# A change to a kernel

A Trainium2 kernel in raw Bass. Each change is traced through the code before it is run; then its result is given, and at the end why.

## The inputs

From the reference program:

~~~python
D_MODEL = 1024
BATCH = 1
SEQ = 512
DEPTH = 1
D_RNN = D_MODEL
RNN_BLOCKS = 16
RNN_BLOCK_W = D_RNN // RNN_BLOCKS
CONV_W = 4
LRU_C = 8.0
HEAD_DIM = 64
N_Q_HEADS = D_MODEL // HEAD_DIM
N_KV_HEADS = 4
GQA_GROUP = N_Q_HEADS // N_KV_HEADS
WINDOW = 128
ATTN_BLOCK = WINDOW
ROPE_THETA = 10000.0
Q_W = N_Q_HEADS * HEAD_DIM
KV_W = N_KV_HEADS * HEAD_DIM
D_FF = 4 * D_MODEL
PLE_DIM = 256
NORM_EPS = 1e-6
IN_WIDTHS = [D_RNN, D_RNN, Q_W, KV_W, KV_W, D_MODEL, D_MODEL]
IN_TOTAL = int(sum(IN_WIDTHS))
SPLIT_IDX = [int(v) for v in np.cumsum(IN_WIDTHS)[:-1]]
DEPTH_2 = 2
ROPE_THETA_2 = 500000.0
MAX_POS_OFFSET = 4096
A_HEAD_DIM = 64
A_HEADS = D_MODEL // (2 * A_HEAD_DIM)
A_ROT = A_HEAD_DIM // 4
A_PATTERNS = ((128, 1), (512, 4), (2048, 16))
B_HEADS = D_MODEL // 128
B_Q_LORA = 3 * D_MODEL // 8
B_KV_LORA = D_MODEL // 4
B_NOPE = 64
B_ROPE = 32
B_V = 64
C_HEAD_DIM = 64
C_HEADS = D_MODEL // (2 * C_HEAD_DIM)
C_ROT = C_HEAD_DIM // 4
CONV_WIDTH = 3
Q_BLOCK = 128
def setup_inputs(seed=0):
    out = dict(first_inputs(seed))
    for name, value in second_inputs(seed + 1).items():
        if name != "x":
            out[name + "_2"] = value
    return out
def setup_inputs(seed=0):
    import zlib
    import numpy as np
    out = dict(_drawn_inputs(seed))
    spreads = {}
    factors = {'g_mix': 8.0,
     'conv_b': 3.671,
     'b_rg': 8.0,
     'b_ig': 8.0,
     'q_gain': 8.0,
     'k_gain': 8.0,
     'sinks': 25.058,
     'g_mlp': 3.841,
     'g_ple': 64.0,
     'ab_q_norm_2': 44.296,
     'ab_w_q_up_2': 4.503,
     'ab_kv_norm_2': 64.0,
     'c_subln_2': 26.367,
     'ffn_conv_b_2': 8.0}
    for name, (base, spread) in spreads.items():
        noise = np.random.default_rng([zlib.crc32(name.encode()), seed]).standard_normal(out[name].shape)
        drawn = base * np.exp(spread * noise) if base else spread * noise
        out[name] = __import__('jax').numpy.asarray(drawn.astype(out[name].dtype))
    for name, factor in factors.items():
        out[name] = (out[name] * factor).astype(out[name].dtype)
    return out
~~~

## The kernel

This version passes the check below. Parts that the changes do not touch are left out, as marked.

~~~python
import math
from contextlib import ExitStack
from dataclasses import dataclass
import numpy as np
import concourse.bass as bass
from concourse import mybir
ALU = mybir.AluOpType
ACT = mybir.ActivationFunctionType
AX = mybir.AxisListType
F32 = mybir.dt.float32
F32R = mybir.dt.float32r
I32 = mybir.dt.int32
P = 128
S = 512
D = 1024
KT = D // P
HD = 64
# ... lines 18 to 21 left out
PLE_KT = 2
# ... lines 23 to 70 left out
    def up(self, sem, *key, by=1):
        self.count[sem] += by
        if not self.writing:
            assert key not in self.value, key
            self.value[key] = (sem, self.count[sem])
            self.chunk_at[key] = self.chunk
        assert self.value[key] == (sem, self.count[sem]), key
        return self.sems[sem], by
    def at(self, *key):
        while key in self.alias:
# ... lines 81 to 86 left out
        for key in keys:
# ... lines 88 to 92 left out
    def then_inc(self, sem, by):
        return self
# ... lines 95 to 100 left out
    def activation(self, *a, **k):
        return self
# ... lines 103 to 106 left out
    def scalar_tensor_tensor(self, *a, **k):
        return self
# ... lines 109 to 122 left out
    def dma_start(self, *a, **k):
        return self
class Plan:
# ... lines 126 to 130 left out
    def add(self, kind, *key, **fields):
        self.steps.append(Step(kind, key, **fields))
    def take(self, home, *events):
        before = self.free.get(home, ())
        self.free[home] = events
        return before
# ... lines 137 to 144 left out
    def this_bank(self, b, *events):
        assert not self.bank_open[b]
        self.uses += 1
        self.bank_used[b] = self.uses
        return self.take(("bank", b), *events)
    def later(self, products, fn):
        self.due.append([products, fn])
# ... lines 152 to 154 left out
    def products(self, jobs, op, kts, operand, offset=0):
# ... lines 156 to 158 left out
        for i, kt in enumerate(kts):
            for job, (tag, name, nt, (b, before)) in enumerate(jobs):
                last = i == len(kts) - 1
# ... lines 162 to 185 left out
    def split(self, op, i, home, src, after, free, hi="act", lo="pool", rows=slice(0, P)):
        before = self.take(home, *free)
        self.add("split", op, i, buf=home, tmp=src, before=before, before_tmp=after, arg=(hi, lo, rows))
# ... lines 189 to 208 left out
def make_plan():
# ... lines 210 to 214 left out
    qk = [("qk", i) for i in range(4)]
    pt = [("pt", i) for i in range(3)]
    X = [("x", i) for i in range(8)]
    class Moment:
# ... lines 219 to 221 left out
        def square(self, src, after, tmps):
# ... lines 223 to 227 left out
            else:
                tmp = p.next_of(*tmps)
                before = p.take(tmp, ("accum", self.norm, k))
                p.add("square", self.norm, k, buf=tmp, tmp=src, before=before, before_tmp=after)
                p.add("accum", self.norm, k, buf=self.parts[i], tmp=tmp, before=self.ready[i],
                      before_tmp=(("square", self.norm, k),), arg=("dve", "pool")[i])
# ... lines 234 to 237 left out
        def root(self, got, scale, eps, per_head=False, out=None, frees=(), over=1, step=None):
# ... lines 239 to 242 left out
            p.add("root", self.norm, bank=b, buf=out or self.parts[0], tmp=self.parts[0], before=p.take(out, *frees) if out else (),
                  before_tmp=p.take(step, ("rstd", self.norm)) if step else (), arg=(scale, eps, over, step))
    def rms_norm(norm, dst, x_event, pair_free, rstd_free):
        mom = Moment(norm, [t[4], t[5]])
        def tile(k):
            tmp = p.next_of("norm_t", t[0:2])
# ... lines 249 to 257 left out
    def add_to_x(stage, n, b, tag, scale=1.0):
# ... lines 259 to 262 left out
    norm_tile, norm_square, norm_finish = rms_norm("mix", a, lambda k: ("load", f"x{k}"), mix_free, (("gate_a_in", 7),))
# ... lines 264 to 269 left out
    def rotate(key, src, src_after, dst_op, dst_i, dst_home, dst_free, matrix, s0, s1, first_bank=(0, 2)):
        b, before = p.bank(*first_bank, ("rot_sin", *key))
        p.add("rotate", *key, bank=b, buf=(src, s0, s1), before=src_after, before_bank=before,
              before_tmp=p.take(s0, ("rot_add", *key)) + p.take(s1, ("hi", dst_op, dst_i), ("lo", dst_op, dst_i)),
# ... lines 274 to 276 left out
    def head_values(key, src, src_after, parts, free):
        b, before = p.bank(0, 2, ("v_lo", *key, len(parts) - 1))
        p.add("head_values", *key, bank=b, buf=src, before=src_after, before_bank=before, arg=parts,
              before_tmp=sum((p.take(("vv", k), *free(k)) for k, _ in parts), ()))
        p.free[src] = p.free.get(src, ()) + (("v_turned", *key),)
    def qkv_first(g):
# ... lines 283 to 288 left out
        for kind, j in [("k", 0)] + [("q", j) for j in range(4)] + [("v", 0)]:
# ... lines 290 to 304 left out
            def norm(mom=mom, s=s, kind=kind, j=j, head=head):
                got = (2, p.this_bank(2, ("rstd" if kind == "k" else "log", mom.norm)))
                mom.root(got, 1.0 / HD, RMS_EPS, per_head=True, frees=(("head_scaled", *head),), step=m[5] if kind == "k" else None)
                def scale():
                    p.add("head_scale", *head, buf=s, tmp=mom.parts[0], before=(("rstd", mom.norm),))
                def turn():
                    dst = ("k1", g, qk[g % 2]) if kind == "k" else ("q", 4 * g + j, h[4 * g + j])
# ... lines 312 to 331 left out
    def window_values(g, i):
# ... lines 333 to 335 left out
        for step in range(width + 2):
            if step < width:
# ... lines 338 to 340 left out
                dst = p.next_of("pt", pt)
                p.split("pt1", key, dst, ("bank", b), (("turned1", *key),), (("pv1", *key),), lo="dve")
                moved.append(dst)
            if step >= 2:
                cb = step - 2
                before = p.this_bank(7, ("att_lo", g, n)) if par == 0 and cb == 0 else ()
                p.add("pv1", g, i, cb, buf=moved[cb], before_bank=before, first=par == 0 and cb == 0,
                      last=par == 1 and cb == width - 1)
# ... lines 349 to 452 left out
    norm_tile, norm_square, norm_finish = rms_norm("mlp", h, lambda k: ("x", "mix", k), (("tile", "w_up", 31),),
                                                   (("relu", 31),))
    def add_mixed(n, b):
        add_to_x("mix", n, b, "w_out")
        norm_tile(n)
# ... lines 458 to 474 stand in the diff
    for grp in range(n_grp):
        def squared_relu(j, b, grp=grp):
            s, u = p.next_of("ffn", t[0:4]), grp * KT + j
            p.add("relu", u, n=u, bank=b, buf=s, before=p.take(s, ("hi", f"up{grp}", j), ("lo", f"up{grp}", j)))
            p.split(f"up{grp}", j, a[j], s, (("relu2", u),), (("tile", f"w_down{grp}", 7),), lo="dve")
# ... lines 480 to 491 left out
    def project_p(layer, n_from, n_to):
        for n in range(n_from, n_to):
            got = p.bank(0, 6, ("ple_p", layer, n))
            tag = f"w_ple_proj{layer}"
            yield from p.products([(tag, tag, n, got)], f"p{layer}", list(range(PLE_KT)), qk[0:2])
            p.add("ple_p", layer, n, n=n, bank=got[0], buf=m[n], before=p.take(m[n], ("ple_mul", layer, n)))
            yield
    def embed(layer, src_op, src, dst_op, dst, dst_free, scaled):
        def gate(n, b):
            g = p.next_of("ple", t[0:2])
            p.add("ple", layer, n, n=n, bank=b, buf=g, before=p.take(g, ("x", f"ple{layer}", n)),
                  before_tmp=p.take(X[n]) + (p.x_now[n],), arg=scaled)
            p.x_now[n] = ("x", f"ple{layer}", n)
            if dst is not None:
                p.split(dst_op, n, dst[n], X[n], (("x", f"ple{layer}", n),), dst_free, lo="dve" if n % 2 else "pool")
                p.free[X[n]] = (("hi", dst_op, n), ("lo", dst_op, n))
# ... lines 508 to 514 stand in the diff
    embed(0, "ple", h, "ab", a, (("tile", "ab_latent", 5),), True)
    p.add("logs")
    def softmax_map(unit, q, k, rows, probs, turned, mask=False, second=False):
        waiting = None
        for qt in range(4):
            b = p.next_of("scores", [2, 3, 4])
            before = p.this_bank(b, ("masked" if mask else "exp", unit, qt))
# ... lines 522 to 533 left out
    def times_values(unit, units, probs, vv, first, last, room, bank_free):
        moved = []
        for ct in range(8):
            if ct < 4:
# ... lines 538 to 540 left out
                dst = room[ct]
                p.split("pt", key, dst, ("bank", b), (("turned", unit, ct),), (("pv", unit, ct),), lo="dve")
                moved.append(dst)
            else:
                c = ct - 4
                before = p.this_bank(7, *bank_free) if c == 0 and first else ()
                p.add("pv", unit, c, n=c, buf=moved[c], tmp=vv, before_bank=before, first=first and c == 0,
                      last=last and c == 3)
# ... lines 549 to 554 left out
        for kind in ("q", "k", "v"):
# ... lines 556 to 636 left out
    def latent_softmax(hh):
        return softmax_map(8 + hh, ("lat_q", hh, qk[2 * (hh % 2)]), ("lat_k", hh, qk[2 * (hh % 2) + 1]), slice(0, B_DIM),
# ... lines 639 to 646 left out
    for slot in range(n_ab + 3):
# ... lines 648 to 652 left out
        elif slot == n_a:
            p.flush()
            p.free["cos", 0], p.free["sin", 0] = (("rot_cos", "ab_", 3, "k"),), (("rot_sin", "ab_", 3, "k"),)
            rotary_tables("b", "freq_b", "sign_b", ("cos", 0), m[6], ("rstd", 0))
            p.add("logs")
            part, steps = latents(), latent_steps
        elif slot < n_a + 1 + B_HEADS:
            part, steps = qkv_latent(slot - n_a - 1), 2 * head_steps
            if slot == n_a + 1:
# ... lines 662 to 670 stand in the diff
        soft, vals = slot - 2, slot - 3
        softmax = None if not 0 <= soft < n_ab else mixture_softmax(soft) if soft < n_a else latent_softmax(soft - n_a)
        values = None if not 0 <= vals < n_ab else mixture_values(vals)
        weave((part, steps), (softmax, 4), (values, 12 if slot == n_ab + 2 else 8, 0.05))
        def values_of(i):
            return (("pv", i, 3),)
        if slot % 2 == 1 and slot < n_a:
            p.later(2, lambda u=slot // 2: head_values(("ab", 2 * u), m[6 + u % 2], (("turn_in", "ab_", u, "v"),), [(0, slice(0, HD))],
                                                       lambda k: values_of(2 * u)))
        if slot % 2 == 0 and 2 <= slot < n_a:
            p.later(2, lambda u=slot // 2 - 1: head_values(("ab", 2 * u + 1), m[6 + u % 2], (("turn_in", "ab_", u, "v"),), [(1, slice(HD, P))],
                                                           lambda k: values_of(2 * u + 1)))
        if slot == n_a:
            head_values(("ab", 7), m[7], (("turn_in", "ab_", 3, "v"),), [(1, slice(HD, P))], lambda k: values_of(7))
        if n_a < slot <= n_a + B_HEADS:
            j = slot - n_a - 1
            p.later(1, lambda j=j: head_values(("ab", 8 + j), m[2 + j % 2], (("kv_up_in", j),), [(j % 2, slice(HD, P))],
                                               lambda k: values_of(8 + j)))
    class TokenSums:
        def __init__(self, ln):
            self.ln, self.x = ln, []
        def tile(self, n, made):
# ... lines 693 to 698 left out
            p.add("ln_square", ln, n, n=n, buf=home, before=p.take(home, read), before_tmp=(made,))
            if n == 0:
                p.free[X[n]] = (("ln_square", ln, 0), ("x_sum", ln, 1))
            elif n < KT - 1:
                p.add("x_sum", ln, n, n=n, buf=t[0], before=p.take(t[0], ("totals", ln)) if n == 1 else (("x_sum", ln, n - 1),),
                      before_tmp=(self.x[0], made) if n == 1 else (made,))
                p.free[X[n]] = (("ln_square", ln, n), ("x_sum", ln, n))
            else:
                p.free[X[n]] = (("ln_square", ln, n), ("totals", ln))
                self.last = home
            if n > 1:
                p.add("square_sum", ln, n - 1, n=n - 1, buf=t[1], tmp=self.before)
# ... lines 711 to 717 stand in the diff
        filler = [(n, p.bank(0, 6, ("ple_p", layer, n))) for n in range(n_from, n_from + KT // 2)]
        def project(i):
            n, got = filler[i]
            run(p.products([(tag, tag, n, got)], f"p{layer}", list(range(PLE_KT)), qk[0:2]))
# ... lines 722 to 745 stand in the diff
            p.x_now[k] = ("x", ln, k)
            p.free[X[k]] = ()
# ... lines 748 to 754 stand in the diff
                p.add("logs")
            sums.tile(n, ("x", stage, n))
        for _, _, n, (b, _) in first:
            add(n, b)
# ... lines 759 to 761 left out
        layer_norm(ln, sums, layer + 1, 0, dst_op, dst, dst_free)
    def conv_ffn(layer, op, src, hidden, out_op, meanwhile=lambda: None):
        gate, up, down, stage = f"ffn_gate{layer}", f"ffn_up{layer}", f"ffn_down{layer}", f"ffn{layer}"
        def hidden_tile(grp, j, ft, b, up_bank):
# ... lines 766 to 769 left out
            p.split(f"hid{layer}{grp}", j, hidden[j], s, (("ffn_mul", layer, ft),), (("tile", f"{down}.{grp}", 7),), lo="dve")
        sums = TokenSums(f"ln_ffn{layer}")
        for grp, g0 in enumerate(range(0, FT2, KT)):
# ... lines 773 to 790 left out
            def add_down(n, b, grp=grp, g0=g0, final=final, step=step):
                add_to_x(step, n, b, f"{down}.{grp}", ALPHA if g0 == 0 else 1.0)
                if final:
                    if n == KT - 3:
                        p.add("logs")
                    sums.tile(n, ("x", step, n))
            p.outputs([(f"{down}.{grp}", down, n) for n in range(KT)], f"hid{layer}{grp}", list(range(g0, g0 + n_j)), hidden, add_down,
                      lambda n, step=step: (("x", step, n),))
            if g0 == 0:
                meanwhile()
# ... lines 801 to 812 stand in the diff
        b, before = p.bank(0, 2, ("lo", "c_vals", hh))
        p.add("turn_v", hh, n=hh, bank=b, buf=m[2], before_bank=before, before=(("turn_in", "c_", hh, "v"),))
        p.free[m[2]] = (("v_turned", "c", hh),)
        p.split("c_vals", hh, ("vv", hh % 2), ("bank", b), (("v_turned", "c", hh),), (("pv", ("c", hh), 3),), lo="dve")
    def diff_softmax(hh):
        q, k = ("c_q", hh, qk[2 * (hh % 2)]), ("c_k", hh, qk[2 * (hh % 2) + 1])
        probs = t[4 * (hh % 2):4 * (hh % 2) + 4]
        waiting = None
        for qt in range(4):
            banks, homes = [], []
            for c in range(2):
                unit = ("c", hh, c)
                b = p.next_of("scores", [2, 3, 4])
                banks.append((b, p.this_bank(b, ("exp", unit, qt))))
                home = probs[qt] if c == 0 else p.next_of("second", m[6:8])
                free = p.take(home, ("turned", ("c", hh), 3)) if c == 0 else p.take(home, ("probs", unit, qt))
                homes.append((home, free))
            p.add("scores2", hh, qt, n=qt, bank=banks[0][0], before_bank=banks[0][1], before=banks[1][1], arg=(q, k, banks[1][0]))
            for c in range(2):
                p.add("softmax", ("c", hh, c), qt, i=p.stat((("c", hh, c), qt)), bank=banks[c][0], buf=homes[c][0], before=homes[c][1])
            def normalise(qt=qt, homes=homes):
                for c in range(2):
                    unit = ("c", hh, c)
                    p.add("probs", unit, qt, n=qt, i=p.stat((unit, qt)), buf=(homes[c][0], probs[qt]), arg=c == 1)
# ... lines 837 to 842 left out
    def diff_values(hh):
# ... lines 844 to 849 left out
        def norm():
            mom.root(p.bank(5, 7, ("log", mom.norm)), 1.0 / P, LN_EPS, frees=(("sub_scaled", hh),))
            def scale():
                p.add("sub_scale", hh, n=hh, buf=m[4], tmp=m[5], before=(("rstd", mom.norm),))
                p.split("c_att", hh, a[hh], m[4], (("sub_scaled", hh),), (("tile", "c_w_out", 7),))
                p.free[m[4]] = (("hi", "c_att", hh), ("lo", "c_att", hh))
            p.later(5, scale)
        p.later(2, norm)
        yield
    for slot in range(C_HEADS + 2):
        if slot < C_HEADS:
# ... lines 861 to 869 stand in the diff
            steps = (KT - 1) * (ahead_1 + ahead_2) - KT
        weave((part, steps),
              (diff_softmax(slot - 1) if 0 <= slot - 1 < C_HEADS else None, 5),
              (diff_values(slot - 2) if 0 <= slot - 2 < C_HEADS else None, 14 if slot == C_HEADS + 1 else 9))
        if slot < C_HEADS:
            p.later(2, lambda hh=slot: diff_values_split(hh))
# ... lines 876 to 885 left out
def program(nc, ctx, dram, n_chunks):
    sb = lambda name, shape, dt=F32: ctx.enter_context(nc.sbuf_tensor(name, shape, dt))
# ... lines 888 to 890 left out
    x_sb = sb("x_resid", [P, KT, S])
# ... lines 892 to 905 left out
    psum = [ctx.enter_context(nc.psum_tensor(f"bank{i}", [P, S], F32)) for i in range(8)]
    ident, ones, ones_head, swap_half, swap_rot = (mats[:, i, :] for i in range(len(MATS)))
    SWAPS = {"swap_half": swap_half, "swap_rot": swap_rot}
    cos_t, sin_t, rstd = cos_sb[:, :], sin_sb[:, :], rstd_sb[:, :]
# ... lines 910 to 917 left out
    def col(name, i=0):
        return vec[:, VEC_AT[name] + i:VEC_AT[name] + i + 1]
# ... lines 920 to 923 left out
    def ap(home):
        name, i = home
        if name == "bank":
            return psum[i][:, :]
        tile = {"t": t_sb, "m": m_sb, "x": x_sb}.get(name)
        if tile is not None:
            return tile[:, i, :]
        return {"cos": cos_t, "sin": sin_t, "rstd": rstd}[name]
# ... lines 932 to 935 left out
        hi, lo = {"a": (a_hi, a_lo), "h": (h_hi, h_lo), "qk": (qk_hi, qk_lo), "pt": (pt_hi, pt_lo)}[name]
# ... lines 937 to 940 left out
    for name in ("mm_done", "act_rounded", "act_value", "w_rounded_act", "w_rounded_dve", "dve_rest", "dve_value",
# ... lines 942 to 944 left out
        events.sems[name] = ctx.enter_context(nc.semaphore(name))
    up = events.up
# ... lines 947 to 953 left out
        key = slot_after[x]
# ... lines 955 to 958 left out
    def tensor_program(q):
# ... lines 960 to 963 left out
        by = "act"
# ... lines 965 to 973 left out
        for s in steps:
# ... lines 975 to 1003 left out
            elif s.kind == "round_by":
                by = s.arg
# ... lines 1006 to 1093 left out
    def scalar_program(q):
# ... lines 1095 to 1110 left out
        for s in steps:
# ... lines 1112 to 1131 left out
            elif s.kind == "root":
                scale, eps, over, step = s.arg
# ... lines 1134 to 1165 left out
            elif s.kind == "convolve":
                n = s.n
                q.wait_ge(("xr", n), ("load", "vec"), *s.before_tmp)
                act.activation(t_sb[:, 6 + n % 2, :], t_sb[:, n % 2, :], ACT.Identity, bias=col("conv_b", n), scale=col("conv_w", 3 * KT + n)
                               ).then_inc(*up("act_value", "conv_0", n))
            elif s.kind == "gate":
                name, k = s.key
                q.wait_ge(("tile", name, k), *s.before)
                act.activation(ap(s.buf), bank, ACT.Sigmoid, bias=col("b_rg" if name == "w_rg" else "b_ig", k)).then_inc(*up("act_value", "gate", name, k))
            elif s.kind == "decay":
# ... lines 1176 to 1178 left out
                act.activation(t_sb[:, par, :], t_sb[:, 2 + par, :], ACT.Exp, scale=c_col).then_inc(*up("act_value", "rec_a", k))
            elif s.kind == "decay_root":
# ... lines 1181 to 1183 left out
                act.activation(gate_i[par], t_sb[:, 2 + par, :], ACT.Tanh, scale=c_col).then_inc(*up("act_value", "rec_t", k))
            elif s.kind == "input_scale":
# ... lines 1186 to 1188 left out
                act.activation(gl, gl, ACT.Gelu_apprx_tanh).then_inc(*up("act_value", "gelu", k))
                q.wait_ge(("rec_w", k))
                act.activation(r, r, ACT.Sqrt, scale=-1.0).then_inc(*up("act_value", "rec_s", k))
            elif s.kind == "gate_a":
                q.wait_ge(("gate_a_in", s.n))
                act.activation(t_sb[:, s.n, :], t_sb[:, s.n, :], ACT.Sigmoid).then_inc(*up("act_value", "gate_a", s.n))
            elif s.kind == "relu":
                q.wait_ge(("relu", s.n))
                act.activation(ap(s.buf), ap(s.buf), ACT.Square).then_inc(*up("act_value", "relu2", s.n))
            elif s.kind == "ple_p":
                layer, n = s.key
                q.wait_ge(("tile", f"w_ple_proj{layer}", n), *s.before)
                act.activation(ap(s.buf), bank, ACT.Copy).then_inc(*up("act_value", "ple_p", layer, n))
            elif s.kind == "ple":
                layer, n = s.key
                g = ap(s.buf)
                if s.arg:
                    q.wait_ge(("ple_in", layer, n))
                    act.activation(g, g, ACT.Sigmoid).then_inc(*up("act_value", "ple_gate", layer, n))
                else:
                    q.wait_ge(("tile", f"w_ple_gate{layer}", n), *s.before)
                    act.activation(g, bank, ACT.Sigmoid).then_inc(*up("act_value", "ple_gate", layer, n))
            elif s.kind == "scores" and s.arg[3]:
                st = stat(s.i)
                q.wait_ge(("masked", *s.key))
                act.activation(ap(s.buf), ap(s.buf), ACT.Exp, bias=st[:, 0:1], scale=-1.0, accum_out=st[:, 1:2]).then_inc(*up("act_value", "exp", *s.key))
            elif s.kind in ("scores", "softmax"):
                st = stat(s.i)
                q.wait_ge(("nmax", *s.key), *s.before)
                act.activation(ap(s.buf), bank, ACT.Exp, bias=st[:, 0:1], accum_out=st[:, 1:2]).then_inc(*up("act_value", "exp", *s.key))
            elif s.kind == "turn_in":
                prefix, n, kind = s.key
                q.wait_ge(("tile", prefix + kind, n), *s.before)
                act.activation(ap(s.buf), bank, ACT.Copy, scale=s.arg).then_inc(*up("act_value", "turn_in", *s.key))
            elif s.kind == "latent":
                q.wait_ge(("tile", "ab_latent", s.n), *s.before)
                act.activation(ap(s.buf), bank, ACT.Copy).then_inc(*up("act_value", "latent", s.n))
# ... lines 1226 to 1232 left out
            elif s.kind == "warm_root":
                act.activation(root_warm, eps_col(LN_EPS), ACT.Ln).then_inc(*up("act_value", "warm", *s.key))
            elif s.kind == "ln_square":
                q.wait_ge(*s.before, *s.before_tmp)
                act.activation(ap(s.buf), x_sb[:, s.n, :], ACT.Square).then_inc(*up("act_value", "ln_square", *s.key))
            elif s.kind == "ln_root":
# ... lines 1239 to 1245 stand in the diff
                act.activation(pair(s.buf)[0], x_sb[:, k, :], ACT.Identity, bias=col(f"{ln[:-1]}_b", int(ln[-1]) * KT + k)
                               ).then_inc(*up("act_rounded", "hi", s.arg, k))
            elif s.kind == "shift_ln":
                ln, k = s.key
                q.wait_ge(("lo", s.arg, k))
                act.activation(x_sb[:, k, :], x_sb[:, k, :], ACT.Identity, bias=col(f"{ln[:-1]}_b", int(ln[-1]) * KT + k)
                               ).then_inc(*up("act_value", "x", ln, k))
            elif s.kind == "ffn_conv":
                layer, ft = s.key
                q.wait_ge(("tile", f"ffn_gate{layer}", ft), *s.before)
                act.activation(ap(s.buf), bank, ACT.Identity, bias=col("ffn_conv_b", layer * FT2 + ft),
                               scale=col("ffn_conv_w", (layer * 3 + 1) * FT2 + ft)).then_inc(*up("act_value", "ffn_mid", layer, ft))
                q.wait_ge(("ffn_conv", layer, ft))
                act.activation(ap(s.buf), ap(s.buf), ACT.Gelu_apprx_tanh).then_inc(*up("act_value", "ffn_gelu", layer, ft))
            elif s.kind == "rotary":
                ang, n_, _ = s.buf
                q.wait_ge(("wrapped", *s.key), *s.before_tmp)
                act.activation(sin_t, ap(n_), ACT.Sin).then_inc(*up("act_value", "sin_raw", *s.key))
                q.wait_ge(("cos_angle", *s.key))
                act.activation(cos_t, ap(ang), ACT.Sin).then_inc(*up("act_value", "cos", *s.key))
            elif s.kind == "diff_lambda":
                q.wait_ge(("lam_done",))
                act.activation(lam2, lam2, ACT.Exp).then_inc(*up("act_value", "lam_exp"))
            elif s.kind == "diff_out":
                q.wait_ge(("pv", ("c", s.n), 3), *s.before)
                act.activation(ap(s.buf), psum[7][:, :], ACT.Copy).then_inc(*up("act_value", "diff_out", s.n))
    def vector_program(q):
# ... lines 1273 to 1285 left out
        for s in steps:
# ... lines 1287 to 1291 left out
            elif s.kind == "split":
# ... lines 1293 to 1295 left out
                if hi_by == "dve":
                    q.wait_ge(*s.before_tmp, *s.before)
                    dve.tensor_copy(hi[rows], ap(s.tmp)[rows]).then_inc(*up("dve_rest", "hi", op, i))
                if lo_by == "dve":
                    q.wait_ge(*s.before_tmp, *s.before, ("hi", op, i))
                    dve.tensor_tensor(lo[rows], ap(s.tmp)[rows], f32(hi[rows]), ALU.subtract).then_inc(*up("dve_rest", "lo", op, i))
            elif s.kind == "gain":
                norm, k = s.key
                gain = {"mix": "g_mix", "mlp": "g_mlp", "ple": "g_ple"}[norm]
                q.wait_ge(("load", "vec"), *s.before_tmp, *s.before)
                dve.tensor_scalar(ap(s.buf), x_sb[:, k, :], col(gain, k), None, ALU.mult).then_inc(*up("dve_value", "gain", norm, k))
            elif s.kind == "accum" and s.arg == "dve":
                q.wait_ge(*s.before, *s.before_tmp)
                dve.tensor_tensor(ap(s.buf), ap(s.buf), ap(s.tmp), ALU.add).then_inc(*up("dve_value", "accum", *s.key))
            elif s.kind == "root" and s.arg[3] is not None:
                scale, eps, over, _ = s.arg
                inv, tmp = ap(s.buf), ap(s.arg[3])
                q.wait_ge(("inverse", *s.key), *s.before_tmp)
                dve.scalar_tensor_tensor(tmp, bank, eps / scale, inv, ALU.add, ALU.mult).then_inc(*up("dve_value", "newton", *s.key))
# ... lines 1315 to 1457 left out
            elif s.kind == "ple":
                layer, n = s.key
                g = ap(s.buf)
                if s.arg:
                    q.wait_ge(("tile", f"w_ple_gate{layer}", n), ("rstd", "ple"), *s.before)
                    dve.tensor_tensor(g, bank, rstd, ALU.mult).then_inc(*up("dve_value", "ple_in", layer, n))
                q.wait_ge(("ple_p", layer, n), ("ple_gate", layer, n))
                dve.tensor_tensor(g, m_sb[:, n, :], g, ALU.mult).then_inc(*up("dve_value", "ple_mul", layer, n))
                q.wait_ge(("ple_mul", layer, n), *s.before_tmp)
                dve.tensor_tensor(x_sb[:, n, :], x_sb[:, n, :], g, ALU.add).then_inc(*up("dve_value", "x", f"ple{layer}", n))
            elif s.kind == "scores" and s.arg[3]:
                at = 3 * P - s.n * P
                q.wait_ge(("scores", *s.key), ("load", "mask", 1), *s.before)
# ... lines 1471 to 1490 left out
            elif s.kind == "gain_latent":
                q.wait_ge(("load", "vec"), *s.before)
                dve.tensor_scalar(ap(s.buf), ap(s.buf), col(*s.arg), None, ALU.mult).then_inc(*up("dve_value", "gain_latent", s.n))
            elif s.kind == "rotate_kpe":
                raw_k, scratch = ap(s.buf), ap(s.tmp)
                q.wait_ge(("sin", "b"), *s.before, *s.before_tmp)
# ... lines 1497 to 1501 left out
            elif s.kind == "root_table":
                q.wait_ge(*s.before, ("cos", "b"), ("sin", "b"))
                dve.tensor_tensor(rstd[PE_ROWS], rstd[PE_ROWS], cos_t[PE_ROWS], ALU.mult).then_inc(*up("dve_value", "root_cos"))
                dve.tensor_tensor(rstd[ROT_ROWS], rstd[ROT_ROWS], sin_t[ROT_ROWS], ALU.mult).then_inc(*up("dve_value", "root_table"))
            elif s.kind == "q_up":
                hh = s.n
                q.wait_ge(("tile", "ab_q_up", hh), ("root_table",), *s.before)
                dve.tensor_tensor(ap(s.buf), bank, rstd, ALU.mult).then_inc(*up("dve_value", "q_up_in", hh))
                q.wait_ge(("q_up_in", hh))
                dve.tensor_tensor(ap(s.buf)[PE_ROWS], ap(s.buf)[PE_ROWS], ap(s.buf)[ROT_ROWS], ALU.add).then_inc(*up("dve_value", "q_rot", hh))
            elif s.kind == "kv_up":
                q.wait_ge(("tile", "ab_kv_up", s.n), ("rstd", "kv_lat"), *s.before)
                dve.tensor_tensor(ap(s.buf), bank, m_sb[:, 7, :], ALU.mult).then_inc(*up("dve_value", "kv_up_in", s.n))
            elif s.kind == "square_sum":
# ... lines 1516 to 1519 left out
                dve.tensor_tensor(ap(s.buf), ap(s.buf), ap(s.tmp), ALU.add).then_inc(*up("dve_value", "square_sum", ln, n))
            elif s.kind == "center":
                q.wait_ge(("x_total", s.key[0]), *s.before)
                dve.scalar_tensor_tensor(x_sb[:, s.n, :], bank, -1.0 / D, x_sb[:, s.n, :], ALU.mult, ALU.add).then_inc(*up("dve_value", "centered", *s.key))
            elif s.kind == "ln_root":
                var, mean_bank = ap(s.buf), psum[s.i][:, :]
                q.wait_ge(("x_total", *s.key), *s.before)
                dve.tensor_scalar(var, mean_bank, 1.0 / D, None, ALU.mult).then_inc(*up("dve_value", "mean", *s.key))
                q.wait_ge(("mean", *s.key))
                dve.tensor_tensor(var, var, var, ALU.mult).then_inc(*up("dve_value", "mean_square", *s.key))
                q.wait_ge(("totals", *s.key), ("mean_square", *s.key))
                dve.scalar_tensor_tensor(var, bank, 1.0 / D, var, ALU.mult, ALU.subtract).then_inc(*up("dve_value", "var", *s.key))
# ... lines 1532 to 1538 stand in the diff
                hi, lo = pair(s.buf)
                q.wait_ge(("hi", s.arg, k))
                dve.scalar_tensor_tensor(lo, x_sb[:, k, :], col(f"{ln[:-1]}_b", int(ln[-1]) * KT + k), f32(hi), ALU.add, ALU.subtract
                                         ).then_inc(*up("dve_rest", "lo", s.arg, k))
            elif s.kind == "ffn_conv":
                layer, ft = s.key
                taps = [col("ffn_conv_w", (layer * 3 + i) * FT2 + ft) for i in range(3)]
# ... lines 1546 to 1554 left out
            elif s.kind == "rotary":
                key = s.key[0]
                ang, n_, pos = (ap(b) for b in s.buf)
                freq, sign = (col(c) for c in s.arg)
# ... lines 1559 to 1561 left out
                q.wait_ge(("load", "pos", key), *s.before_tmp)
                dve.tensor_copy(ang, pos.bitcast(I32)).then_inc(*up("dve_value", "angle", key))
                q.wait_ge(("angle", key), ("load", "vec"))
# ... lines 1565 to 1585 left out
            elif s.kind == "diff_lambda":
                lam_raw = ap(s.buf[0])[:, 0:4 * HD].rearrange("p (a b d) -> p a b d", a=2, b=2)
                prod = ap(s.buf[1])[:, 0:2 * HD].rearrange("p (a d) -> p a d", a=2)
                q.wait_ge(("load", "lambda"), *s.before)
                dve.tensor_tensor(prod, lam_raw[:, :, 0, :], lam_raw[:, :, 1, :], ALU.mult).then_inc(*up("dve_value", "lam_prod"))
                q.wait_ge(("lam_prod",))
                dve.tensor_reduce(lam2, prod, AX.X, ALU.add).then_inc(*up("dve_value", "lam_done"))
# ... lines 1593 to 1596 left out
                dve.tensor_scalar(subln, col("subln"), 1.0 - LAMBDA_INIT, None, ALU.mult).then_inc(*up("dve_value", "subln"))
            elif s.kind == "sub_scale":
                hh = s.n
                q.wait_ge(*s.before, ("square", ("sub", hh), 0), ("subln",))
                dve.scalar_tensor_tensor(ap(s.buf), ap(s.buf), subln, ap(s.tmp), ALU.mult, ALU.mult).then_inc(*up("dve_value", "sub_scaled", hh))
    def pool_program(q):
# ... lines 1603 to 1616 left out
        for s in steps:
# ... lines 1618 to 1627 left out
            elif s.kind == "split":
                op, i = s.key
                hi_by, lo_by, rows = s.arg
                if lo_by == "pool":
                    hi, lo = pair(s.buf)
                    q.wait_ge(*s.before_tmp, *s.before, ("hi", op, i))
                    pool.tensor_tensor(lo[rows], ap(s.tmp)[rows], f32(hi[rows]), ALU.subtract).then_inc(*up("pool_rest", "lo", op, i))
            elif s.kind == "accum" and s.arg == "pool":
                q.wait_ge(*s.before, *s.before_tmp)
                pool.tensor_tensor(ap(s.buf), ap(s.buf), ap(s.tmp), ALU.add).then_inc(*up("pool_value", "accum", *s.key))
            elif s.kind == "constants":
                for i, part in enumerate((v_hi, v_lo)):
                    for k in range(2):
                        pool.memset(f32(part[:, k, :, :])[:, :, (1 - k) * HD:(2 - k) * HD], 0.0).then_inc(
                            *(up("pool_value", "zero_v_part", i, k) if (i, k) != (1, 1) else up("pool_value", "zero_v")))
            elif s.kind == "rotate":
                src, s0, _ = s.buf
                table = [("load", "rope0")] if s.key[0] in (0, 1) else [("cos", "a" if s.key[0] == "ab_" else "c")]
                q.wait_ge(*s.before, *table, *s.before_tmp)
# ... lines 1647 to 1652 left out
            elif s.kind == "x_sum":
                ln, n = s.key
                q.wait_ge(*s.before, *s.before_tmp)
                pool.tensor_tensor(ap(s.buf), x_sb[:, 0, :] if n == 1 else ap(s.buf), x_sb[:, n, :], ALU.add).then_inc(*up("pool_value", "x_sum", ln, n))
    def sync_program(q):
        sp = q.engine
        chunk = [0]
        def load(x):
            if x >= RAW_SLOTS:
                q.wait_ge(("w_lo", x - RAW_SLOTS))
            sp.dma_start(raw[:, x % RAW_SLOTS, :], dram["weights"](x)).then_inc(*up(f"load_w{x % RAW_SLOTS}", "load_w", x, by=16))
        def load_until(c):
            while chunk[0] < n_chunks and (chunk[0] < RAW_SLOTS or chunk_free(chunk[0] - RAW_SLOTS, c)):
                load(chunk[0])
                chunk[0] += 1
        for x in range(RAW_SLOTS):
            load(x)
        chunk[0] = RAW_SLOTS
        sp.dma_start(mats[:, :, :], dram["mats"]).then_inc(*up("load_mats", "load", "mats", by=16))
        n_mm = 0
        for s in steps:
# ... lines 1674 to 1677 left out
            elif s.kind == "constants":
                sp.dma_start(cos_t, dram["rope1"][0]).then_inc(*up("load_rope0", "load", "rope0", by=16))
                sp.dma_start(sin_t, dram["rope1"][1]).then_inc(*up("load_rope1", "load", "rope1", by=16))
                sp.dma_start(band, dram["band"]).then_inc(*up("load_band", "load", "band", by=16))
                sp.dma_start(sinks, dram["sinks"]).then_inc(*up("load_sinks", "load", "sinks", by=16))
            elif s.kind == "load_p":
                layer, k = s.key
                q.wait_ge(*s.before)
                sp.dma_start(ap(s.buf), dram[f"p{layer}"][k * P:(k + 1) * P, :]).then_inc(*up("load_p", "load", f"p{layer}{k}", by=16))
            elif s.kind == "load_mask":
                q.wait_ge(*s.before)
                sp.dma_start(mask[:, 0:S], dram["mask"][3]).then_inc(*up("load_mask", "load", "mask", 0, by=16))
                sp.dma_start(mask[:, S:], dram["mask"][0][:, P:]).then_inc(*up("load_mask", "load", "mask", 1, by=16))
# ... lines 1691 to 1699 stand in the diff
        q.wait_ge(("stored", KT - 1))
    for writing in (False, True):
        events.begin(writing)
        tensor_program(Queue(nc.tensor if writing else Counting(), events))
# ... lines 1704 to 1708 left out
def build(nc, dram, n_chunks):
    with ExitStack() as ctx:
        return program(nc, ctx, dram, n_chunks)
def n_weight_tiles():
    first = KT * (2 * KT + 8 + 2 + 2 + 2 * KT) + 2 * KT + 3 * KT * KT + 2 * KT * D_FF1 // P + KT * KT + PLE_KT * KT
    mixer_ab = KT * (12 + QL + KVL + 1) + B_HEADS * (QL + KVL) + KT * KT
    mixer_c = KT * 3 * C_HEADS + KT * KT
    return first + mixer_ab + mixer_c + 2 * (3 * KT * FT2 + KT * KT + PLE_KT * KT)
def kernel(**inputs):
# ... lines 1718 to 1804 left out
    handle = {n: nc.dram_tensor("in_" + n, v.shape, mybir.dt.from_np(v.dtype), kind="ExternalInput").ap() for n, v in arrays.items()}
    weights = nc.dram_tensor("in_weights", (n_chunks, P, CHUNK_TILES * P), F32, kind="ExternalInput").ap()
    dram = dict(handle)
# ... lines 1808 to 1810 left out
        dram[n] = bass.AP(tensor=one.tensor, offset=one.offset, ap=[[0, P], [1, arrays[n].shape[1]]])
    dram["out"] = nc.dram_tensor("out", (D, S), F32, kind="ExternalOutput").ap()
# ... lines 1813 to 1822 left out
~~~

## The check

Each version is built for the chip and then run in the instruction-level simulator with its race detector on. The run must end, and the outputs must be finite and agree with the reference within bounds. A version can fail by a data race, a semaphore race, a deadlock, NaN or inf, wrong values, a read of memory that it has not written, or a refusal by the build. The simulator fills memory that was never written with NaN and refuses most reads of bytes that still belong to an earlier tile.

## Change 1, to the kernel above

~~~diff
--- before.py
+++ after.py
@@ -458,17 +458,20 @@
         norm_square(n)
     p.add("logs")
     p.outputs([("w_out", "w_out", n) for n in range(KT)], "merged", ALL_K, a, add_mixed, lambda n: (("x", "mix", n),))
-    p.later(3, norm_finish)
+    p.later(8, norm_finish)
     def rotary_tables(key, freq, sign, ang, n_, pos):
         cos_sin = p.take(("cos", 0)) + p.take(("sin", 0))
         p.add("rotary", key, buf=(ang, n_, pos), arg=(freq, sign), before=p.take(pos, ("angle", key)),
               before_tmp=p.take(ang, ("cos", key)) + p.take(n_, ("wrapped", key)) + cos_sin)
         p.free["cos", 0], p.free["sin", 0] = (("cos", key),), (("sin", key),)
-    def load_p(layer):
+    def load_p(layer, homes):
         for k in range(PLE_KT):
-            p.add("load_p", layer, k, n=k, buf=m[7], before=p.take(m[7], ("hi", f"p{layer}", k), ("lo", f"p{layer}", k)))
-            p.split(f"p{layer}", k, qk[k], m[7], (("load", f"p{layer}{k}"),), (("tile", f"w_ple_proj{layer}", 7),))
-    load_p(0)
+            p.add("load_p", layer, k, n=k, buf=homes[k], before=p.take(homes[k], ("hi", f"p{layer}", k), ("lo", f"p{layer}", k)))
+    def split_p(layer, homes):
+        for k in range(PLE_KT):
+            p.split(f"p{layer}", k, qk[k], homes[k], (("load", f"p{layer}{k}"),), (("tile", f"w_ple_proj{layer}", 7),))
+    load_p(0, m[6:8])
+    split_p(0, m[6:8])
     ple_tile, ple_square, ple_finish = rms_norm("ple", h, lambda k: ("x", "down3", k), (("tile", "w_ple_gate0", 7),),
                                                 (("ple_in", 0, 7),))
     n_grp = D_FF1 // D
@@ -508,7 +511,7 @@
         tag = f"w_ple_gate{layer}"
         p.outputs([(tag, tag, n) for n in range(KT)], src_op, ALL_K, src, gate,
                   lambda n: (("ple_in", layer, n),) if scaled else (("ple_gate", layer, n),))
-    p.later(3, ple_finish)
+    p.later(8, ple_finish)
     run(project_p(0, 0, KT))
     p.flush()
     p.add("load_mask", before=(("nmax1", 1, 7, 1, 1),))
@@ -662,9 +665,12 @@
                 part, steps = chained(norm_latents(), part), 3 * head_steps + 1
         elif slot == n_a + 1 + B_HEADS:
             p.flush()
+            load_p(1, m[0:2])
             jobs_1, steps_1 = outputs_ahead("ab_w_out", "ab_att", h, "mix0", 0, ahead_1, 0, 2)
             part, steps = some_of(steps_1, KT), KT
         else:
+            split_p(1, m[0:2])
+            p.add("load_lambda", buf=m[6], before=p.take(m[6], ("lam_prod",)))
             jobs_2, steps_2 = outputs_ahead("ab_w_out", "ab_att", h, "mix0", ahead_1, ahead_1 + ahead_2, 2, 5)
             part = chained(some_of(steps_1, (KT - 1) * ahead_1 - KT), some_of(steps_2, (KT - 1) * ahead_2))
             steps = (KT - 1) * (ahead_1 + ahead_2) - KT
@@ -711,7 +717,7 @@
             self.before = home
     def layer_norm(ln, sums, layer, n_from, op, dst, dst_free):
         p.add("totals", ln, bank=7, before_bank=p.this_bank(7, *(("centered", ln, k) for k in range(KT))), buf=(t[0], t[1]),
-              tmp=sums.last, before=p.this_bank(6, ("var", ln)), before_tmp=(sums.x[KT - 1],))
+              tmp=sums.last, before=p.this_bank(6, ("scaled", ln, KT - 1)), before_tmp=(sums.x[KT - 1],))
         def center(k):
             p.add("center", ln, k, n=k, bank=7, before=p.take(X[k]) + (p.x_now[k],))
         tag = f"w_ple_proj{layer}"
@@ -722,24 +728,19 @@
         def evacuate(i):
             n, got = filler[i]
             p.add("ple_p", layer, n, n=n, bank=got[0], buf=m[n], before=p.take(m[n], ("ple_mul", layer, n)))
-        p.add("ln_root", ln, bank=6, i=7, buf=t[6], before=p.take(t[6], *(("scaled", ln, k) for k in range(KT))))
-        center(0)
-        center(1)
-        center(2)
-        project(0)
-        project(1)
-        evacuate(0)
-        evacuate(1)
-        project(2)
-        project(3)
+        p.add("ln_root", ln, bank=6, i=7, buf=t[6], before=p.take(t[6], ("rstd", ln)))
+        for k in range(3):
+            center(k)
+        for i in range(KT // 2):
+            project(i)
         for k in range(KT):
-            p.add("scale_ln", ln, k, n=k, tmp=t[6], buf=dst[k], before=p.take(dst[k], *dst_free), arg=op)
-            if k + 3 < KT:
-                center(k + 3)
+            p.add("scale_ln", ln, k, n=k, bank=6, buf=dst[k], before=p.take(dst[k], *dst_free), arg=op)
+            if k < KT // 2:
+                evacuate(k)
             if k > 0:
                 p.add("rest_ln", ln, k - 1, n=k - 1, buf=dst[k - 1], arg=op)
-            if k in (0, 1):
-                evacuate(k + 2)
+                if k + 2 < KT:
+                    center(k + 2)
         p.add("rest_ln", ln, KT - 1, n=KT - 1, buf=dst[KT - 1], arg=op)
         for k in range(KT):
             p.add("shift_ln", ln, k, n=k, arg=op)
@@ -748,7 +749,6 @@
     def project_norm(name, layer, op, src, dst_op, dst, dst_free, first):
         stage, ln = f"mix{layer}", f"ln_mix{layer}"
         sums = TokenSums(ln)
-        load_p(layer + 1)
         def add(n, b):
             add_to_x(stage, n, b, name, ALPHA)
             if n == KT - 3:
@@ -801,12 +801,12 @@
         layer_norm(sums.ln, sums, layer + 1, KT // 2, out_op, src, (("tile", f"w_ple_gate{layer + 1}", 7),))
     run(steps_1)
     run(steps_2)
+    p.add("diff_lambda", buf=(m[6], m[7]), before=p.take(m[7], ("lam_done",)))
     p.free["cos", 0], p.free["sin", 0] = (("root_table",),), (("root_table",),)
     project_norm("ab_w_out", 0, "ab_att", h, "ffn_in0", a, (("tile", "ffn_up0", FT2 - 1),), jobs_1 + jobs_2)
     conv_ffn(0, "ffn_in0", a, h, "ple_in1", lambda: rotary_tables("c", "freq_ac", "sign_ac", t[6], m[6], m[7]))
     embed(1, "ple_in1", a, "c", h, (("tile", "c_v", 7),), False)
     p.add("logs")
-    p.add("diff_lambda", buf=(m[6], m[7]), before=p.take(m[6], ("lam_done",)) + p.take(m[7], ("lam_done",)))
     def qkv_diff(hh):
         yield from qkv_of("c_", hh, "c", h, qk[2 * (hh % 2):2 * (hh % 2) + 2], (("scores", ("c", hh, 1), 3),), m[2], m[3], lambda: ("rstd", 0))
     def diff_values_split(hh):
@@ -861,9 +861,11 @@
             part, steps = qkv_diff(slot), 3 * KT
         elif slot == C_HEADS:
             p.flush()
+            load_p(2, m[0:2])
             jobs_1, steps_1 = outputs_ahead("c_w_out", "c_att", a, "mix1", 0, ahead_1, 0, 2)
             part, steps = some_of(steps_1, KT), KT
         else:
+            split_p(2, m[0:2])
             jobs_2, steps_2 = outputs_ahead("c_w_out", "c_att", a, "mix1", ahead_1, ahead_1 + ahead_2, 2, 5)
             part = chained(some_of(steps_1, (KT - 2) * ahead_1 - KT), some_of(steps_2, (KT - 2) * ahead_2),
                            some_of(steps_1, ahead_1), some_of(steps_2, ahead_2))
@@ -1239,7 +1241,7 @@
                 q.wait_ge(("var", *s.key))
                 act.activation(ap(s.buf), ap(s.buf), ACT.Ln, bias=eps_col(LN_EPS)).then_inc(*up("act_value", "log", *s.key))
                 q.wait_ge(("log", *s.key))
-                act.activation(ap(s.buf), ap(s.buf), ACT.Exp, scale=-0.5).then_inc(*up("act_value", "rstd", *s.key))
+                act.activation(bank, ap(s.buf), ACT.Exp, scale=-0.5).then_inc(*up("act_value", "rstd", *s.key))
             elif s.kind == "scale_ln":
                 ln, k = s.key
                 q.wait_ge(("scaled", ln, k), *s.before)
@@ -1532,7 +1534,7 @@
             elif s.kind == "scale_ln":
                 ln, k = s.key
                 q.wait_ge(("rstd", ln), ("centered", ln, k))
-                dve.scalar_tensor_tensor(x_sb[:, k, :], x_sb[:, k, :], col(f"{ln[:-1]}_g", int(ln[-1]) * KT + k), ap(s.tmp), ALU.mult, ALU.mult
+                dve.scalar_tensor_tensor(x_sb[:, k, :], x_sb[:, k, :], col(f"{ln[:-1]}_g", int(ln[-1]) * KT + k), bank, ALU.mult, ALU.mult
                                          ).then_inc(*up("dve_value", "scaled", ln, k))
             elif s.kind == "rest_ln":
                 ln, k = s.key
@@ -1691,9 +1693,9 @@
             elif s.kind == "rotary":
                 q.wait_ge(*s.before)
                 sp.dma_start(ap(s.buf[2]).bitcast(I32), dram["positions"]).then_inc(*up("load_pos", "load", "pos", s.key[0], by=16))
-            elif s.kind == "diff_lambda":
+            elif s.kind == "load_lambda":
                 q.wait_ge(*s.before)
-                sp.dma_start(ap(s.buf[0])[:, 0:4 * HD], dram["c_lambda"]).then_inc(*up("load_lambda", "load", "lambda", by=16))
+                sp.dma_start(ap(s.buf)[:, 0:4 * HD], dram["c_lambda"]).then_inc(*up("load_lambda", "load", "lambda", by=16))
         for k in range(KT):
             q.wait_ge(("x", "ple2", k))
             sp.dma_start(dram["out"][k * P:(k + 1) * P, :], x_sb[:, k, :]).then_inc(*up("stored", "stored", k, by=16))
~~~

### Trace

1. Hunks in order.
 - `later(3…)` becomes `later(8…)` for norm_finish. `load_p` is split into `load_p(layer, homes)` and `split_p(layer, homes)`. Layer 0 uses m[6], m[7] instead of m[7] twice.
 - `later(8, ple_finish)`.
 - Layer 1: `load_p(1, m[0:2])` at slot n_a+1+B_HEADS; `split_p` and `load_lambda` (m[6]) one slot later.
 - `layer_norm`: bank 6 is held until ("scaled", ln, 7), t[6] until ("rstd", ln), and the center/evacuate order changes.
 - `load_p(layer + 1)` is removed from project_norm.
 - `diff_lambda` moves earlier and takes only m[7].
 - Layer 2: load at slot C_HEADS, split at the next slot.
 - ACT writes rstd to `bank`. DVE scale_ln reads `bank`.
 - Sync: the lambda DMA now hangs on `load_lambda`.

2. `later(8, …)`: does the delay lose the finish? `later` appends `[products, fn]` to a list. `p.flush()` follows `run(project_p(0, 0, KT))` for the ple one. For the mix one the first user is rms_norm "mlp" data, consumed through ("rstd", …) events. The countdown body is left out. Nothing printed makes 8 products too many: w_up runs 64 products or more, and `p.flush()` covers the ple one. No fault is shown.

3. Layer-0 p loads. The new plan order is load_p(0,0) into m[6], load_p(0,1) into m[7], split(p0,0), split(p0,1).
 - The old loop was load 0, split 0, load 1, split 1, both loads in m[7]. Its second `p.take(m[7], …)` returned ("hi","p0",0), ("lo","p0",0), so the second DMA was issued only after the first had landed and been read.
 - Now the second `p.take(homes[1], …)` returns the events of m[7]'s previous tenant, all planned before either load. None of them can depend on load 0.

4. Semaphore arithmetic for those two DMAs. The sync program runs `q.wait_ge(*s.before)` and then `sp.dma_start(ap(s.buf), …).then_inc(*up("load_p", "load", f"p{layer}{k}", by=16))`.
 - The semaphore name is the constant "load_p" for both k, and the diff does not touch it.
 - `up` gives `self.count[sem] += by`. So ("load","p00") is (load_p, 16) and ("load","p01") is (load_p, 32).
 - `split_p` for k=0 has before_tmp (("load","p00"),), so the hi/lo readers of m[6] wait for load_p ≥ 16.

5. Can load_p reach 16 without load 0 being whole? The two DMAs are adjacent steps on the sync queue, and the second waits for nothing of the first.
 - The Trainium skill, on why a DMA increments its semaphore by 16, says up to 16 engines post a +1 each on their own. It says that two DMAs in flight sharing one semaphore can let the first's wait pass on the second's early increments.
 - Its note on HWDGE ordering adds that completion is not FIFO per issuing engine. With 10 increments from load 0 and 6 from load 1, the value is 16 while 6 engines of load 0 are outstanding.
 - Each p load covers 128 partitions, so k=16 engines apply. The wait at 16 can be met by different increments. The question closes as a fault.

6. Could a neighbouring wait order them? Any weight load issued between the two steps waits for ("w_lo", x−RAW_SLOTS), which concerns weight chunks, not p00. The lines 1674 to 1677 run per step and are left out, but `split` of p00 stands after both loads in the plan. A sync-side wait for the split would have to be in `s.before`, and it is not. A wait for 32 by the reader of p01 is sound; the wait for 16 is not.

7. The same shape for layers 1 and 2. `load_p(1, m[0:2])` gives values 48 and 64; `load_p(2, m[0:2])` gives 80 and 96. Layer 1's first load comes after layer 0's buffers were consumed: the w_ple_proj0 tiles need the splits, and the later embed work stands between. Within each pair the 48 and 80 waits have the same fault as 16.

8. Other shared DMA semaphores. The mask pair shares "load_mask", but the printed waiter names ("load", "mask", 1), the full total of 32. "stored" is waited for only at its last value. rope0 and rope1 have separate semaphores, and raw weights have one per slot. So load_p is the one with an intermediate wait over two DMAs in flight.

9. `load_lambda`: m[6] is taken with ("lam_prod",). DVE's diff_lambda waits ("load","lambda") and m[7]'s former events through `*s.before`, then writes prod in m[7] and reads m[6]. The step's second buffer is still `s.buf[1]`, and the sync branch uses `ap(s.buf)` for the single home. The names match. The "lam_exp" use of lam2 is after ("lam_done",). No fault.

10. Layer norm ordering. center(0..2) come first; inside the loop k=1..5 gives center(3..7).
 - scale_ln 3 comes at k=3, after center 3 at k=1. scale_ln 7 at k=7 comes after center 7 at k=5. All eight are covered.
 - evacuate(k) runs for k=0..3 after all four projects. Each of the four fillers holds its own bank from `p.bank(0, 6, …)`. ACT's scale_ln 0 waits for scaled 0, which needs rstd and centered 0, both ahead in their queues. No cycle appears.

11. Rstd in bank 6. ACT writes fp32 to PSUM, which is legal. DVE's var read of bank 6 completes before ACT's Ln (`q.wait_ge(("var", …))`), and Exp waits for "log".
 - DVE reads with `q.wait_ge(("rstd", ln), …)`, taking x_sb from SBUF and one PSUM input, so the limit of one PSUM tensor holds.
 - ACT does not touch the bank afterwards. Release at ("scaled", ln, 7) is the last DVE reader. Bank 7, read by center, is a different bank.
 - t[6] is read last by Exp, whose event is ("rstd", ln), the new release. This closes.

12. split_p(1, …) takes qk[0:2] one slot earlier than before. The last latent softmax is planned in slot n_ab+1 (soft = n_ab−1), and the split is in slot n_ab+2, so all latent scores are planned before it. For C the last diff_softmax is in slot C_HEADS and the split is in C_HEADS+1. This closes.

13. Weighing. The bank 6, t[6], lambda and qk changes hold on the printed lines. The fault that stands on every schedule is the wait for load_p ≥ 16 with two unordered 16-increment DMAs on that one semaphore, first met at layer 0 and repeated at 48 and 80. It also leaves the read of m[6] unordered with its DMA, but the root is the semaphore, so the forecast is a report on the semaphore wait.

Verdict before the run: it fails with a semaphore race (chance of passing: 7 in 100).

### Result

The version failed with a semaphore race.

~~~text
SemaphoreRace: Activation (I-12976) waits for semaphore $117 load_p >= 16, which can be met by SP (I-21333) (incremented it to 16) and also by SP (I-21336) (incremented it to 32): on hardware the wait may pass after either.
~~~

## Trying a fix

Step 5 found it: Activation I-12976 is the hi copy of p00, waiting for load_p >= 16; SP I-21333 is load 0 and I-21336 is load 1. Every split of a pair needs the pair's full total (32, 64, 96), which keeps both loads in flight.

~~~diff
--- before.py
+++ after.py
@@ -470,5 +470,5 @@
     def split_p(layer, homes):
         for k in range(PLE_KT):
-            p.split(f"p{layer}", k, qk[k], homes[k], (("load", f"p{layer}{k}"),), (("tile", f"w_ple_proj{layer}", 7),))
+            p.split(f"p{layer}", k, qk[k], homes[k], (("load", f"p{layer}{PLE_KT - 1}"),), (("tile", f"w_ple_proj{layer}", 7),))
     load_p(0, m[6:8])
     split_p(0, m[6:8])
~~~

Both splits of a layer now wait for the pair's last total, which needs all 32 increments, so no order of arrival can pass it early. Loads of later layers should come after these waits through the projections. Both loads precede both splits in the plan, so no cycle arises. The mask pair already works this way. The remaining risk is another fault of this large change, in the delayed finishes or the moved buffers. Chance of passing: 78 in 100.

The patched version passed the check.

The run confirms that waiting for the pair's last total removes the reported race and that no further fault shows in the check; the version was not run on a chip. The patch cures the fault and keeps both loads in flight. It gives up the split of k=0 while load 1 is still landing. A semaphore per load, in the sync branch's `up("load_p", …)`, would keep that overlap. The other hunks were not tested alone.

## Why change 1 failed

Where DMAs share a semaphore, a wait for a count is safe only if every increment it did not count comes after the wait or after the increments that it counted. Load 1's increments came after neither. Before the change, both loads used m[7], and `p.take(m[7], …)` held the second until the hi and lo of the first had read it. The Trainium skill's DMA page gives the chip's side: the early pass was observed on trn2 with stale partitions, so the split could read m[6] before it has fully landed.

The trace in hindsight. The forecast was right, and steps 3 to 5 decided it: different homes, values 16 and 32, and no wait of the second DMA for anything of the first.

The message settles the doubt of step 6: nothing ordered the second load behind the first. The waits for 48 and 80 in step 7 follow from the code, but the message names only the one for 16.

The patched version keeps the bank 6, t[6], center order, lambda and qk changes, and the check found nothing in them, which bears out steps 9 to 12 for the check alone. Step 2 rested on the left-out countdown body of `later`, and the patched version keeps the 8 too.

To carry over. When two DMAs that share one semaphore move from a reused buffer to separate buffers, check whether the reuse was what kept the second behind the reader of the first. If it was, and nothing else orders the second load, an intermediate wait such as 16 of 32 is no longer sound. The first load's readers can wait for the full total, each load can have its own semaphore, or the second load can be held until the first has completed or its wait has passed.
